# A change to a kernel

A Trainium2 kernel in Tile for eight cores. Each change is traced through the code before it is run; then its result is given, and at the end why.

## The inputs

From the reference program:

~~~python
D_MODEL = 1024
BATCH = 1
SEQ = 256
DEPTH = 1
HEAD_DIM = 64
SWA_Q_HEADS = 6
SWA_KV_HEADS = 2
SWA_WINDOW = 128
SWA_BLOCK = 128
MOBA_HEADS = 6
MOBA_BLOCK = 256
MOBA_TOPK = 3
MOBA_Q_CHUNK = 64
MEM_HEADS = 4
MEM_LEN = 256
N_BRANCH = 3
D_FF = 2816
LN_EPS = 1e-5
DN_ALPHA = (2 * DEPTH) ** 0.25
DN_BETA = (8 * DEPTH) ** -0.25
SWA_Q_W = SWA_Q_HEADS * HEAD_DIM
SWA_KV_W = SWA_KV_HEADS * HEAD_DIM
MOBA_W = MOBA_HEADS * HEAD_DIM
MEM_W = MEM_HEADS * HEAD_DIM
GATE_W = N_BRANCH * D_MODEL
IN_W = SWA_Q_W + 2 * SWA_KV_W + 3 * MOBA_W + MEM_W + GATE_W
kernel_name = 'hybrid_swa_moba_mem_macaron_deepnorm'
_drawn_inputs = setup_float32
def setup_float32(seed: int = 0) -> dict:
    key = jax.random.key(0)
    ks = jax.random.split(key, 24)
    f32 = jnp.float32
    def w(k, shape, fan_in, gain=1.0):
        return jax.random.normal(k, (DEPTH,) + shape, f32) * (gain * fan_in ** -0.5)
    def small(k, shape, s=0.02):
        return jax.random.normal(k, (DEPTH,) + shape, f32) * s
    return {
        'x': jax.random.normal(ks[0], (BATCH, SEQ, D_MODEL), f32),
        'mem': jax.random.normal(ks[1], (BATCH, MEM_LEN, D_MODEL), f32),
        'ffn1_w_gate': w(ks[2], (D_MODEL, D_FF), D_MODEL),
        'ffn1_w_up': w(ks[3], (D_MODEL, D_FF), D_MODEL),
        'ffn1_w_down': w(ks[4], (D_FF, D_MODEL), D_FF, DN_BETA),
        'ln1_g': 1.0 + small(ks[5], (D_MODEL,)),
        'ln1_b': small(ks[6], (D_MODEL,)),
        'w_in': w(ks[7], (D_MODEL, IN_W), D_MODEL),
        'b_in': small(ks[8], (IN_W,)),
        'attn_sinks': small(ks[9], (SWA_Q_HEADS,), 0.5),
        'w_mem_kv': w(ks[10], (D_MODEL, 2 * MEM_W), D_MODEL),
        'b_mem_kv': small(ks[11], (2 * MEM_W,)),
        'w_proj_swa': w(ks[12], (SWA_Q_W, D_MODEL), SWA_Q_W, DN_BETA),
        'w_proj_moba': w(ks[13], (MOBA_W, D_MODEL), MOBA_W, DN_BETA),
        'w_proj_mem': w(ks[14], (MEM_W, D_MODEL), MEM_W, DN_BETA),
        'w_out': w(ks[15], (D_MODEL, D_MODEL), D_MODEL, DN_BETA),
        'ln2_g': 1.0 + small(ks[16], (D_MODEL,)),
        'ln2_b': small(ks[17], (D_MODEL,)),
        'ffn2_w_gate': w(ks[18], (D_MODEL, D_FF), D_MODEL),
        'ffn2_w_up': w(ks[19], (D_MODEL, D_FF), D_MODEL),
        'ffn2_w_down': w(ks[20], (D_FF, D_MODEL), D_FF, DN_BETA),
        'ln3_g': 1.0 + small(ks[21], (D_MODEL,)),
        'ln3_b': small(ks[22], (D_MODEL,)),
    }
def setup_float32(seed=0):
    import zlib
    import numpy as np
    out = dict(_drawn_inputs(seed))
    spreads = {}
    factors = {'mem': 3.52,
     'b_in': 8.0,
     'attn_sinks': 64.0,
     'w_mem_kv': 3.406,
     'b_mem_kv': 26.915,
     'w_proj_mem': 3.377,
     'ln2_g': 2.836,
     'ln2_b': 2.837,
     'ln3_g': 7.582,
     'ln3_b': 7.794,
     'w_proj_swa': 6.004,
     'w_proj_moba': 4.859}
    for name, (base, spread) in spreads.items():
        noise = np.random.default_rng([zlib.crc32(name.encode()), seed]).standard_normal(out[name].shape)
        drawn = base * np.exp(spread * noise) if base else spread * noise
        out[name] = __import__('jax').numpy.asarray(drawn.astype(out[name].dtype))
    for name, factor in factors.items():
        out[name] = (out[name] * factor).astype(out[name].dtype)
    return out
def setup_inputs():
    return {k: jnp.asarray(v).astype(jnp.bfloat16) for k, v in setup_float32(0).items()}
~~~

## The kernel

This version passes the check below.

~~~python
from contextlib import ExitStack
import numpy as np
from concourse import mybir
import concourse.bass as bass
ALL = ("core_a", "core_b", "hbm")
F32 = mybir.dt.float32
BF16 = mybir.dt.bfloat16
I32 = mybir.dt.int32
ACT = mybir.ActivationFunctionType
OP = mybir.AluOpType
AX = mybir.AxisListType
GROUPS = [list(range(8))]
ALPHA = 2.0 ** 0.25
EPS = 1e-5
NEG = -1e30
def input_shard_spec():
    return {
        "ffn1_w_gate": (None, None, ALL),
        "ffn1_w_up": (None, None, ALL),
        "ffn1_w_down": (None, ALL, None),
        "ffn2_w_gate": (None, None, ALL),
        "ffn2_w_up": (None, None, ALL),
        "ffn2_w_down": (None, ALL, None),
        "w_proj_swa": (None, None, ALL),
        "w_proj_moba": (None, None, ALL),
        "w_proj_mem": (None, None, ALL),
        "w_out": (None, ALL, None),
    }
def core_tables():
    cols = np.zeros((8, 8), np.int32)
    vals = np.zeros((8, 8), np.float32)
    slope = [2.0 ** (-8.0 * (h + 1) / 6.0) for h in range(6)]
    for c in range(8):
        t, i = c // 3, c % 3
        if t == 0:
            q0, q1, k, v = 64 * i, 192 + 64 * i, 384, 512
            sl, lo, hi = (slope[i], slope[i + 3]), 0.0, 127.0
            s0, s1 = i, i + 3
        elif t == 1:
            q0, q1, k, v = 640 + 128 * i, 704 + 128 * i, 1024 + 128 * i, 1408 + 128 * i
            sl, lo, hi = (slope[2 * i], slope[2 * i + 1]), 0.0, 1e9
            s0, s1 = 2, 5
        else:
            q0, q1, k, v = 1792 + 128 * i, 1856 + 128 * i, 1280, 1664
            sl, lo, hi = (0.0, 0.0), -1e9, 1e9
            s0, s1 = 2, 5
        mem_off = 128 * i if t == 2 else 0
        cols[c] = [q0, q1, k, v, mem_off, s0, s1, 2048 + 128 * c]
        vals[c] = [sl[0], sl[1], lo, hi, 0.0, 0.0 if t == 2 else 1.0, 0.0 if t == 0 else -NEG, -1.0 if t == 0 else 0.0]
    return cols, vals
def kernel(tc, ins, outs):
    nc = tc.nc
    cols_np, vals_np = core_tables()
    cols_d = None
    vals_d = nc.inline_tensor(vals_np, name="core_vals")
    out = outs[0]
    sync_dep = mybir.DependencyInfo(mybir.DependencyClass.Sync, mybir.DependencyReason.DATA)
    class Index:
        def __init__(self, eng):
            self.eng = eng
            self.pid = eng.partition_id()
            self.on_mem = (self.pid + 2) // 8
            self.on_x = 1 - self.on_mem
        def col(self, j):
            vals = cols_np[:, j]
            e = int(vals[0])
            for m in range(1, 8):
                d = int(vals[m]) - int(vals[m - 1])
                if d:
                    e = ((self.pid + (8 - m)) // 8) * d + e
            return self.eng.snap(e, min_val=int(vals.min()), max_val=int(vals.max()))
    with tc.sbuf_pool(name="sb", bufs=1) as sb, tc.psum_pool(name="ps", bufs=7) as psp, tc.psum_pool(name="pw", bufs=1) as pwp, tc.sbuf_pool(name="wk", bufs=4) as wk, tc.manual_schedule(), ExitStack() as stack:
        V, A, G, T = nc.vector, nc.scalar, nc.gpsimd, nc.tensor
        def bank(shape, dtype=F32, name="bank"):
            return psp.tile(shape, dtype, name=name, tag="bank")
        def tile(shape, dtype, name):
            return sb.tile(shape, dtype, name=name)
        def load(dst, src, trigger=None, eng=None, **kw):
            i = (eng or nc.sync).dma_start(out=dst, in_=src, **kw)
            if trigger is not None:
                tc.add_manual_dep(i.ins, trigger.ins.name, sync_dep, reason="load follows the send")
        x_sb = tile([128, 2, 1024], BF16, "x_sb")
        for t in range(2):
            load(x_sb[:, t], ins["x"][0, 128 * t:128 * t + 128, :])
        def ffn_tiles(n):
            return [tile([128, 8, 352], BF16, f"wg{n}"), tile([128, 8, 352], BF16, f"wu{n}"), tile([128, 3, 1024], BF16, f"wd{n}")]
        def load_in(n, w, k, half, trigger=None):
            src = ins[f"ffn{n}_w_{('gate', 'up')[k]}"][0].rearrange("(j p) f -> p j f", p=128)
            load(w[k][:, 4 * half:4 * half + 4], src[:, 4 * half:4 * half + 4], trigger)
        def load_down(n, w, part, trigger=None):
            src = ins[f"ffn{n}_w_down"][0]
            if part == 0:
                load(w[2][:, 0:2], src[0:256].rearrange("(b p) d -> p b d", p=128), trigger)
            else:
                load(w[2][:96, 2], src[256:352], trigger)
        w1, w2 = ffn_tiles(1), ffn_tiles(2)
        for k, half in ((0, 0), (0, 1), (1, 0)):
            load_in(1, w1, k, half)
        warm = tile([128, 512], BF16, "warm")
        V.memset(warm[:], 0.0)
        ones = tile([128, 128], BF16, "ones")
        V.memset(ones[:], 1.0 / 1024.0)
        mean_col = tile([128, 1], BF16, "mean_col")
        V.memset(mean_col[:], 1.0 / 128.0)
        eps16 = tile([128, 1], F32, "eps16")
        V.memset(eps16[:], 16.0 * EPS)
        mem_sb = tile([128, 2, 1024], BF16, "mem_sb")
        ident1 = tile([128, 130], BF16, "ident1")
        ident = ident1[:, 0:128]
        V.memset(ident1[:, 128:129], 1.0)
        V.memset(ident1[:, 129:130], -1.0)
        G.memset(ident[:], 0.0)
        G.affine_select(out=ident[:], in_=ident[:], compare_op=OP.not_equal, fill=1.0, base=0, pattern=[[-1, 128]], channel_multiplier=1)
        rcvs = [[tile([128, 8, 64], BF16, f"rcv{n}_{k}") for k in range(4)] for n in (1, 2, 3)]
        gath1 = [tile([128, 2, 8, 64], BF16, f"gath1_{k}") for k in range(4)]
        gath2 = [tile([128, 1, 8, 64], BF16, f"gath2_{k}") for k in range(4)]
        gsts = [tile([128, 8, 48], F32, f"gst{n}") for n in (1, 2)]
        og = [tile([128, 8, 128], BF16, f"og{t}") for t in range(2)]
        zgt = tile([128, 8, 256], BF16, "zg")
        zg = [zgt[32 * j:32 * j + 32] for j in range(4)]
        received = [r[:] for rs in rcvs for r in rs] + [g_[:, 0] for g_ in gath1 + gath2] + [g_[:] for g_ in gsts + og] + zg
        cc = stack.enter_context(tc.collective(replica_groups=GROUPS, shared_outs=received, sems=len(received)))
        pp = Index(G)
        cv = tile([128, 8], F32, "cv")
        load(cv[:], vals_d[bass.ds(pp.pid, 1), :].broadcast_to([128, 8]), eng=G)
        sink = tile([128, 2], BF16, "sink")
        for h in range(2):
            load(sink[:, h:h + 1], ins["attn_sinks"][0:1, bass.ds(pp.col(5 + h), 1)].broadcast_to([128, 1]), eng=G)
        dist = tile([128, 2, 256], F32, "dist")
        G.iota(dist[:], pattern=[[128, 2], [-1, 256]], base=0, channel_multiplier=1, allow_small_or_imprecise_dtypes=True)
        lnr1 = tile([16, 128], BF16, "lnr1")
        lnr2 = tile([32, 128], BF16, "lnr2")
        for i, s_ in enumerate("gb"):
            load(lnr1[8 * i:8 * i + 8], ins[f"ln1_{s_}"][0].rearrange("(j p) -> j p", p=128), eng=A)
        corr = tile([128, 384], BF16, "corr")
        corrg = tile([128, 384], BF16, "corrg")
        corr2 = [tile([128, 384], BF16, f"corr2{k}") for k in range(2)]
        for b_ in (corrg, corr2[0], corr2[1]):
            V.memset(b_[:], 0.0)
        brow = tile([33, 384], BF16, "brow")
        browg = tile([33, 384], BF16, "browg")
        for b_ in (brow, browg, corr):
            V.memset(b_[:], 0.0)
        stats = [tile([128, 48], F32, f"stat{n}") for n in (1, 2)]
        for st_ in stats:
            V.memset(st_[:], 0.0)
            V.memset(st_[0:2, 32:48].bitcast(BF16), 1.0)
        gb1, gb2 = tile([128, 8, 33], BF16, "gb1"), tile([128, 8, 33], BF16, "gb2")
        for g_ in (gb1, gb2):
            V.memset(g_[:], 0.0)
        b_in, b_mkv = ins["b_in"][0], ins["b_mem_kv"][0]
        rows = lambda ap: ap.unsqueeze(0)
        q0, q1, kc, vc, mo, gc = (pp.col(j) for j in (0, 1, 2, 3, 4, 7))
        load(brow[0:1, 0:64], rows(b_in[bass.ds(q0, 64)]), eng=G)
        load(brow[0:1, 64:128], rows(b_in[bass.ds(q1, 64)]), eng=G)
        load(brow[0:1, 128:256], rows(b_in[bass.ds(kc, 128)]), eng=G, cond=pp.on_x)
        load(brow[0:1, 256:384], rows(b_in[bass.ds(vc, 128)]), eng=G, cond=pp.on_x)
        load(brow[1:2, 128:256], rows(b_mkv[bass.ds(mo, 128)]), eng=G, cond=pp.on_mem)
        load(brow[1:2, 256:384], rows(b_mkv[bass.ds(mo + 256, 128)]), eng=G, cond=pp.on_mem)
        load(browg[0:1].rearrange("o (b n) -> o b n", b=3), rows(b_in[bass.ds(gc, 2176)].rearrange("(b n) -> b n", n=128)[0::8]), eng=G)
        sp = Index(nc.sync)
        V.memset(mem_sb[:], 0.0)
        load_in(1, w1, 1, 1)
        for i, n in enumerate("23"):
            for k, s_ in enumerate("gb"):
                r0 = 16 * i + 8 * k
                load(lnr2[r0:r0 + 8], ins[f"ln{n}_{s_}"][0].rearrange("(j p) -> j p", p=128))
        for part in range(2):
            load_down(1, w1, part)
        for t in range(2):
            load(mem_sb[:, t], ins["mem"][0, 128 * t:128 * t + 128, :], cond=sp.on_mem)
        off = [sp.col(j) if j not in (5, 6) else None for j in range(8)]
        w_in = ins["w_in"][0].rearrange("(j p) n -> p j n", p=128)
        w_mkv = ins["w_mem_kv"][0].rearrange("(j p) n -> p j n", p=128)
        wq = tile([128, 8, 128], BF16, "wq")
        wkv = [tile([128, 2 * 8 * 128], BF16, f"wkv{c}") for c in range(2)]
        wgt = tile([128, 8, 384], BF16, "wgt")
        wpr = tile([128, 8, 128], BF16, "wpr")
        wo = tile([128, 1024], BF16, "wo")
        def load_kv(c, trigger=None, parts=1):
            dst = wkv[c][:].rearrange("p (a j n) -> p a j n", a=2, j=8)
            for q in range(parts):
                js = slice(q * 8 // parts, (q + 1) * 8 // parts)
                load(dst[:, 0, js], w_in[:, js, bass.ds(off[2 + c], 128)], trigger, cond=sp.on_x)
                load(dst[:, 1, js], w_mkv[:, js, bass.ds(off[4] + 256 * c, 128)], trigger, cond=sp.on_mem)
                trigger = None
        for h in range(2):
            load(wq[:, :, 64 * h:64 * h + 64], w_in[:, :, bass.ds(off[h], 64)])
        load_kv(0)
        te = Index(T)
        sel = T.snap(te.on_mem, min_val=0, max_val=1)
        selw = T.snap(te.on_mem * 1024, min_val=0, max_val=1024)
        wps = pwp.tile([128, 512], F32, name="wps")
        def keep_warm(n):
            for _ in range(n):
                T.matmul(wps[:], lhsT=warm[:, 0:128], rhs=warm[:], start=True, stop=True)
        A.preload_act_table_set("exp_and_others")
        def transposes(src, t, j0, n):
            pt = bank([128, n, 128], BF16)
            for j in range(n):
                c = 128 * (j0 + j)
                T.transpose(pt[:, j], src[:, t, c:c + 128], ident[:])
            return pt
        def fm(fb):
            return min(128, 352 - 128 * fb)
        def mm_in(dst, w, fb, rhs, js, stop=True):
            m = fm(fb)
            for j in js:
                T.matmul(dst[:m], lhsT=w[:, j, 128 * fb:128 * fb + m], rhs=rhs(j), start=j == 0, stop=stop and j == 7, skip_group_check=True)
        def down(w, hT, groups, n, rstd=None, between=()):
            parts = [tile([128, 8, 2, 32], BF16, f"part{n}_{k}") for k in range(4)]
            def mm(pd, js, fbs):
                for p, j in zip(pd, js):
                    for fb in fbs:
                        m = fm(fb)
                        T.matmul(p[:], lhsT=w[2][:m, fb, 128 * j:128 * j + 128], rhs=hT[:m, fb], start=fb == 0, stop=fb == 2, skip_group_check=True)
            early = 2 if n == 3 else 1
            pds = [[bank([128, 256]) for _ in range(2)] for _ in range(early)]
            for i in range(early):
                mm(pds[i], groups[i], (0, 1))
            for i in range(4):
                if i < early:
                    pd = pds[i]
                    mm(pd, groups[i], (2,))
                else:
                    pd = [bank([128, 256]) for _ in range(2)]
                    mm(pd, groups[i], (0, 1, 2))
                evac(parts[i], pd, rstd)
                if i < len(between):
                    between[i]()
            return parts
        def evac(part, pd, rstd=None, share=False):
            for e in range(2):
                s = pd[e][:].rearrange("p (s t) -> p s t", t=32)
                if rstd is not None and share and e == 1:
                    raw = wk.tile([128, 256], F32, name="pre")
                    A.activation(raw[:], pd[e][:], ACT.Copy)
                    G.tensor_tensor(part[:, :, e], raw[:].rearrange("p (s t) -> p s t", t=32), rstd, OP.mult)
                elif rstd is not None:
                    V.tensor_tensor(part[:, :, e], s, rstd, OP.mult)
                elif e == 0:
                    V.tensor_copy(part[:, :, e], s)
                else:
                    A.activation(part[:, :, e], s, ACT.Copy)
        sem_at = [0]
        def exchange(dsts, srcs, pattern, kind):
            trigs, incs = [], []
            sems = cc.sems[sem_at[0]:sem_at[0] + len(dsts)]
            sem_at[0] += len(dsts)
            for d, s, sem in zip(dsts, srcs, sems):
                incs.append(cc.remote_dma_broadcast_einops(d, s, remote_sem=sem, **{kind: pattern}))
                trigs.append(cc.last_trigger)
            for d, inc, sem in zip(dsts, incs, sems):
                cc.wait_inc(sem, inc, acquire=[d])
            return trigs
        def reduce_send(parts, n):
            rcv = rcvs[n - 1]
            trigs = exchange([r[:] for r in rcv], [p[:].rearrange("p s j t -> p s (j t)") for p in parts], "R p S f -> S p R f", "rearrange")
            return rcv, trigs
        def split(r32, n):
            hi, lo = tile([128, 8, 32], BF16, f"hi{n}"), tile([128, 8, 32], BF16, f"lo{n}")
            G.tensor_copy(hi[:], r32[:])
            G.tensor_tensor(lo[:], r32[:], hi[:], OP.subtract)
            return hi, lo
        def reduce_gather(rcv, res, g, scale, n, gath, fill, tail=None, tail2=None):
            sg = g
            yy = tile([128, 8, 2, 32], BF16, f"yy{n}")
            ygs, accs = [], []
            for k in range(4):
                acc = bank([128, 2, 32])
                accs.append(acc)
                js = slice(2 * k, 2 * k + 2)
                for i, r_ in enumerate(res):
                    T.matmul(acc[:], lhsT=ident[:], rhs=r_[:, js], start=i == 0, stop=False)
                for r in range(8):
                    T.matmul(acc[:], lhsT=ident[:], rhs=rcv[k][:, r], start=False, stop=r == 7)
                fill(k)
                yg = tile([128, 2, 32], BF16, f"yg{n}_{k}")
                ygs.append(yg)
                for first in ((True, False) if k == 0 else (False, True)):
                    if first:
                        V.tensor_tensor(yg[:], acc[:], sg[:, js].unsqueeze(2).broadcast_to([128, 2, 32]), OP.mult)
                    else:
                        V.tensor_scalar_mul(yy[:, js, 0], acc[:], scale)
                A.activation(yy[:, js, 1], yy[:, js, 0], ACT.Square)
            trigs = exchange([t_[:, 0] for t_ in gath], [y[:].rearrange("p j t -> p (j t)") for y in ygs], "R p f -> S p R f", "repeat")
            yf = tile([128, 8, 32], F32, f"yf{n}")
            for k in range(4):
                A.activation(yf[:, 2 * k:2 * k + 2], accs[k][:], ACT.Copy, scale=scale)
            if tail is not None:
                tail()
            st = bank([128, 2, 32])
            for j in range(8):
                T.matmul(st[:], lhsT=ones[:], rhs=yy[:, j], start=j == 0, stop=j == 7)
            if tail2 is not None:
                tail2()
            m2 = tile([128, 32], F32, f"m2{n}")
            mean = tile([128, 32], F32, f"mean{n}")
            var = tile([128, 32], F32, f"var{n}")
            stat = stats[n - 1]
            A.activation(m2[:], st[:, 0], ACT.Square)
            V.scalar_tensor_tensor(var[:], st[:, 1], EPS, m2[:], OP.add, OP.subtract)
            V.tensor_copy(mean[:], st[:, 0])
            V.tensor_scalar_mul(stat[32:33, 32:48].bitcast(BF16), mean[32:33], -1.0)
            A.activation(stat[:, 0:32], var[:], ACT.Abs_reciprocal_sqrt)
            V.tensor_tensor(stat[0:1, 32:48].bitcast(BF16), var[0:1], stat[0:1, 0:32], OP.mult)
            gst = gsts[n - 1]
            (ts,) = exchange([gst[:]], [stat[:]], "R p f -> S p R f", "repeat")
            return gst, (yf, mean, stat), trigs, ts
        def normalized(parts_, n, lnT, o):
            yf, mean, stat = parts_
            xn = tile([128, 8, 32], F32, f"xn{n}")
            bc = lambda ap: ap.unsqueeze(1).broadcast_to([128, 8, 32])
            bj = lambda ap: ap.unsqueeze(2).broadcast_to([128, 8, 32])
            G.tensor_tensor(xn[:], yf[:], bc(mean[:]), OP.subtract)
            G.tensor_tensor(xn[:], xn[:], bc(stat[:, 0:32]), OP.mult)
            G.tensor_tensor(xn[:], xn[:], bj(lnT[:, o:o + 8]), OP.mult)
            G.tensor_tensor(xn[:], xn[:], bj(lnT[:, o + 8:o + 16]), OP.add)
            return xn
        keep_warm(3)
        xT = tile([128, 8, 256], BF16, "xT")
        for t in range(2):
            for half in range(2):
                for q in range(2):
                    o = 4 * half + 2 * q
                    pt = transposes(x_sb, t, o, 2)
                    dst = xT[:, o:o + 2, 128 * t:128 * t + 128]
                    if q:
                        A.activation(dst, pt[:], ACT.Copy)
                    else:
                        V.tensor_copy(dst, pt[:])
        rhs0 = lambda j: xT[:, j]
        g1 = [bank([128, 256]) for _ in range(3)]
        hT1 = tile([128, 3, 256], BF16, "hT1")
        for half in range(2):
            for fb in range(3):
                mm_in(g1[fb], w1[0], fb, rhs0, range(4 * half, 4 * half + 4))
        bad = tile([128, 2, 256], F32, "bad")
        bad2 = tile([128, 2, 256], F32, "bad2")
        abias = tile([128, 2, 2, 256], F32, "abias")
        S = tile([128, 2, 2, 257], F32, "S")
        V.tensor_scalar(bad[:], dist[:], cv[:, 2:3], -NEG, OP.is_lt, OP.mult)
        V.tensor_scalar(bad2[:], dist[:], cv[:, 3:4], -NEG, OP.is_gt, OP.mult)
        V.tensor_tensor(bad[:], bad[:], bad2[:], OP.add)
        def mask_bias(t, h):
            V.scalar_tensor_tensor(abias[:, h, t], dist[:, t], cv[:, h:h + 1], bad[:, t], OP.mult, OP.add)
        def mask_sinks():
            for h in range(2):
                for t in range(2):
                    V.scalar_tensor_tensor(S[:, h, t, 256:257], sink[:, h:h + 1], cv[:, 7:8], cv[:, 6:7], OP.mult, OP.add)
        fx, nfx = cv[:, 5:6], tile([128, 1], F32, "nfx")
        V.tensor_scalar(nfx[:], fx, -1.0, 1.0, OP.mult, OP.add)
        def act_h(hT, fb, g, u):
            m = fm(fb)
            th = wk.tile([128, 256], F32, name="th")
            a = wk.tile([128, 256], F32, name="a")
            A.activation(th[:m], g[:m], ACT.Tanh, scale=0.5)
            V.scalar_tensor_tensor(a[:m], th[:m], 1.0, g[:m], OP.add, OP.mult)
            return lambda: V.tensor_tensor(hT[:m, fb], a[:m], u[:m], OP.mult)
        u1 = [bank([128, 256]) for _ in range(3)]
        fin = [act_h(hT1, fb, g1[fb], u1[fb]) for fb in range(3)]
        A.preload_act_table_set("abs_reciprocal_sqrt_and_small")
        for fb in range(3):
            mm_in(u1[fb], w1[1], fb, rhs0, range(4))
        pln = bank([128, 64], BF16)
        T.transpose(pln[:, 0:16], lnr1[:], ident[:16, :16])
        ln1T = tile([128, 16], BF16, "ln1T")
        V.tensor_copy(ln1T[:], pln[:, 0:16])
        pln2 = bank([128, 32], BF16)
        T.transpose(pln2[:], lnr2[:], ident[:32, :32])
        ln23 = tile([128, 32], BF16, "ln23")
        V.tensor_copy(ln23[:], pln2[:])
        def gb_fill(dst, lnT):
            for s_ in range(2):
                V.tensor_copy(dst[:, :, 32 - 32 * s_], lnT[:, 8 * s_:8 * s_ + 8])
        gb_fill(gb1, ln1T)
        gb_fill(gb2, ln23)
        sg1, sg2 = tile([128, 8], F32, "sg1"), tile([128, 8], F32, "sg2")
        V.tensor_scalar_mul(sg1[:], ln1T[:, 0:8], 0.25)
        V.tensor_scalar_mul(sg2[:], ln23[:, 0:8], 0.5)
        for fb in range(3):
            mm_in(u1[fb], w1[1], fb, rhs0, range(4, 8))
            fin[fb]()
        res0 = tile([128, 8, 32], F32, "res0")
        G.tensor_scalar_mul(res0[:], xT[:, :, bass.ds(pp.pid * 32, 32)], ALPHA / 0.25)
        res0 = split(res0, 0)
        pairs = [(0, 1), (2, 3), (4, 5), (6, 7)]
        mask_bias(0, 0)
        part1 = down(w1, hT1, pairs, 1, None, [lambda t=t, h=h: mask_bias(t, h) for t, h in ((0, 1), (1, 0), (1, 1))])
        rcv1, trigs = reduce_send(part1, 1)
        first_sends = trigs
        for half in range(2):
            for t in range(2):
                pt = transposes(mem_sb, t, 4 * half, 4)
                for k2 in range(2):
                    dst = gath1[2 * half + k2][:, 1, 4 * t:4 * t + 4].rearrange("p r (e t) -> p e r t", e=2)
                    s = pt[:, 2 * k2:2 * k2 + 2].rearrange("p e (r t) -> p e r t", t=32)
                    if k2:
                        A.activation(dst, s, ACT.Copy)
                    else:
                        V.tensor_copy(dst, s)
        def load_gate(j, trigger=None):
            load(wgt[:, j].rearrange("p (b n) -> p b n", b=3), w_in[:, j, bass.ds(off[7], 2176)].rearrange("p (b n) -> p b n", n=128)[:, 0::8], trigger)
        pcor = bank([33, 256])
        def pcor_out(n):
            return wps[:33, 256:384] if n == 2 else pcor[:, 128 * n:128 * n + 128]
        def pcor_mm(n, first):
            for j in range(8):
                w = wkv_at(j, n - 1) if n else wq[:, j]
                T.matmul(pcor_out(n), lhsT=gb1[:, j], rhs=w, start=(first or n == 2) and j == 0, stop=j == 7, skip_group_check=True)
        wkv_at = lambda j, c: wkv[c][:, bass.ds(selw + 128 * j, 128)]
        def fill1(k):
            pass
        gst1, own1, trigs, ts = reduce_gather(rcv1, res0, sg1, 0.25, 1, gath1, fill1, None, lambda: (pcor_mm(0, True), pcor_mm(1, False)))
        load_gate(0, trigs[0])
        load_kv(1, trigs[3])
        for j in range(1, 8):
            load_gate(j)
        for h in range(2):
            load(wpr[64 * h:64 * h + 64, 0:3], ins["w_proj_swa"][0, 192 * h:192 * h + 192].rearrange("(i p) n -> p i n", p=64))
        load(wpr[:, 3:6], ins["w_proj_moba"][0].rearrange("(i p) n -> p i n", p=128))
        load(wpr[:, 6:8], ins["w_proj_mem"][0].rearrange("(i p) n -> p i n", p=128))
        load(wo[:], ins["w_out"][0])
        load_in(2, w2, 0, 0)
        A.preload_act_table_set("exp_and_others")
        pq, pk, pv = bank([128, 256]), bank([128, 256]), bank([128, 2, 136])
        def rhs1(j, dyn=False):
            g = gath1[j // 2][:].rearrange("p a r (e t) -> p a e r t", e=2)
            return g[:, bass.ds(sel, 1), j % 2] if dyn else g[:, 0, j % 2]
        rrows1 = gst1[:, :, 32:48].bitcast(BF16)
        rstd1 = gst1[:, :, 0:32]
        V.tensor_tensor(corr[:33, 0:128], pcor[:, 0:128], brow[:, 0:128], OP.add)
        def kv_row(n):
            c = slice(128 * n, 128 * n + 128)
            V.scalar_tensor_tensor(corr[:33, c], pcor_out(n), fx[:33], brow[:, c], OP.mult, OP.add)
        selp = G.snap(pp.on_mem, min_val=0, max_val=1)
        rv = tile([128, 256], BF16, "rv")
        rs = [tile([128, 256], BF16, f"rs{i}") for i in range(2)]
        xv = tile([128, 8, 256], BF16, "xv")
        for k in range(4):
            for e in range(2):
                G.tensor_copy(xv[:, 2 * k + e].rearrange("p (r t) -> p r t", t=32), gath1[k][:, bass.ds(selp, 1), :, 32 * e:32 * e + 32])
        G.tensor_copy(rv[:].rearrange("p (r t) -> p r t", t=32), rrows1)
        r3 = [r_[:].rearrange("p (r t) -> p r t", t=32) for r_ in rs]
        G.tensor_copy(r3[0], rstd1)
        G.tensor_tensor(r3[1], rstd1, r3[0], OP.subtract)
        def qkv(n, js):
            for j in js:
                w = wkv_at(j, n - 1) if n else wq[:, j]
                T.matmul((pq, pk, pv)[n][:], lhsT=w, rhs=rhs1(j, n > 0), start=j == 0, stop=False, skip_group_check=True)
        def tok_v():
            for j in range(8):
                for t in range(2):
                    T.matmul(pv[:, t, 0:128], lhsT=xv[:, j, 128 * t:128 * t + 128], rhs=wkv_at(j, 1), start=j == 0 and t == 0, stop=False, skip_group_check=True)
        def tok_v_fin():
            for t in range(2):
                T.matmul(pv[:, t, 0:128], lhsT=rv[:, 128 * t:128 * t + 128], rhs=corr[:, 256:384], start=False, stop=True, skip_group_check=True)
        def qkv_fin(n):
            T.matmul((pq, pk, pv)[n][:], lhsT=corr[:, 128 * n:128 * n + 128], rhs=rrows1, start=False, stop=True, skip_group_check=True)
        kv_row(1)
        mask_sinks()
        for k in range(4):
            for n in (1, 0):
                qkv(n, (2 * k, 2 * k + 1))
                if k == 3:
                    qkv_fin(n)
        v3 = lambda ap: ap.rearrange("p (r t) -> p r t", t=32)
        rkv = tile([128, 256], F32, "rkv")
        V.tensor_scalar(v3(rkv[:]), rstd1, fx, nfx[:], OP.mult, OP.add)
        qT = tile([128, 256], BF16, "qT")
        kT = tile([128, 256], BF16, "kT")
        V.tensor_tensor(kT[:], pk[:], rkv[:], OP.mult)
        for t in range(2):
            c = slice(128 * t, 128 * t + 128)
            V.scalar_tensor_tensor(v3(qT[:, c]), v3(pq[:, c]), -0.125, rstd1[:, 4 * t:4 * t + 4], OP.mult, OP.mult)
        xn1 = normalized(own1, 1, ln1T, 0)
        def gate_chunk(j):
            for b, dst in enumerate(pgs):
                T.matmul(dst, lhsT=wgt[:, j, 128 * b:128 * b + 128], rhs=rhs1(j), start=b != 1 and j == 0, stop=False, skip_group_check=True)
        def gate_rows():
            for j in range(8):
                for b in range(3):
                    T.matmul(pcg[:, b], lhsT=wgt[:, j, 128 * b:128 * b + 128], rhs=gb1[:, j, 0:33:32], start=b == 0 and j == 0, stop=j == 7, skip_group_check=True)
            V.tensor_copy(pcgt[:, :, 0:33:32], pcg)
        def gate_rows_fin():
            for b in range(3):
                T.transpose(pcr[:, 128 * b:128 * b + 128], pcgt[:, b], ident[:])
            V.tensor_tensor(corrg[:33], pcr, browg[:], OP.add)
        def gate_fin(dst, b, last):
            T.matmul(dst, lhsT=corrg[:, 128 * b:128 * b + 128], rhs=rrows1, start=False, stop=last, skip_group_check=True)
        pg01, pg2 = bank([128, 2, 256]), bank([128, 256])
        pgs = [pg01[:, 0], pg01[:, 1], pg2[:]]
        pcr = wps[:33, 64:256].bitcast(BF16)
        pcg = wps[:, 0:6].rearrange("p (b s) -> p b s", b=3)
        pcgt = tile([128, 3, 33], BF16, "pcgt")
        V.memset(pcgt[:], 0.0)
        gate_chunk(0)
        units = [(t, h) for t in range(2) for h in range(2)]
        s_ps = {}
        sbk = [bank([128, 2, 256]) for _ in range(2)]
        for t, h in units:
            hp = slice(64 * h, 64 * h + 64)
            T.matmul(sbk[h][:, t], lhsT=qT[hp, 128 * t:128 * t + 128], rhs=kT[hp], start=True, stop=True)
            s_ps[t, h] = sbk[h][:, t]
        Ps, diags = {}, {}
        def ttr(t, h):
            nm = wk.tile([128, 1], F32, name="nm")
            V.tensor_tensor_reduce(out=S[:, h, t, 0:256], in0=s_ps[t, h], in1=abias[:, h, t], scale=1.0, scalar=S[:, h, t, 256:257], op0=OP.add, op1=OP.min, accum_out=nm[:])
            P = wk.tile([128, 257], BF16, name="P")
            den = wk.tile([128, 1], F32, name="den")
            A.activation(P[:], S[:, h, t], ACT.Exp, bias=nm[:], scale=-1.0, accum_out=den[:])
            Ps[t, h] = (P, den)
        def diag(t, h):
            rd = wk.tile([128, 1], F32, name="rd")
            V.reciprocal(rd[:], Ps[t, h][1][:])
            d = wk.tile([128, 128], BF16, name="diag")
            V.tensor_scalar(d[:], ident[:], rd[:], None, OP.mult)
            diags[t, h] = d
        ttr(0, 0)
        ttr(0, 1)
        ttr(1, 0)
        pcor_mm(2, False)
        kv_row(2)
        ttr(1, 1)
        tok_v()
        prc = wps[:, 0:2]
        for t in range(2):
            for i in range(2):
                T.matmul(prc[:, t:t + 1], lhsT=rs[i][:, 128 * t:128 * t + 128], rhs=mean_col[:], start=t == 0 and i == 0, stop=i == 1, skip_group_check=True)
        gate_chunk(1)
        rcol = tile([128, 2], F32, "rcol")
        V.tensor_scalar(rcol[:], prc, fx, nfx[:], OP.mult, OP.add)
        diag(0, 0)
        diag(0, 1)
        diag(1, 0)
        diag(1, 1)
        def pt_mm(t):
            ppt = [b_[:, 0:256].rearrange("p (h n) -> p h n", h=2) if t == 0 else b_[:, 0].rearrange("p (h n) -> p h n", h=2) for b_ in ((pq, pk) if t == 0 else sbk)]
            for h in range(2):
                for kt in range(2):
                    T.matmul(ppt[kt][:, h], lhsT=Ps[t, h][0][:, 128 * kt:128 * kt + 128], rhs=diags[t, h][:], start=True, stop=True)
            return ppt
        def pt_evac(t, ppt):
            PT = wk.tile([128, 2, 2, 128], BF16, name="PT")
            V.tensor_copy(PT[:, 0], ppt[0])
            A.activation(PT[:, 1], ppt[1], ACT.Copy)
            return PT
        pvo = bank([128, 256])
        po = pvo[:, 0:256].rearrange("p (t n) -> p t n", t=2)
        def pv_mm(t, PT):
            for h in range(2):
                hp = slice(64 * h, 64 * h + 64)
                for kt in range(2):
                    T.matmul(po[hp, t], lhsT=v[:, kt, hp], rhs=PT[:, kt, h], start=kt == 0, stop=kt == 1)
            oT = wk.tile([128, 128], BF16, name="oT")
            V.tensor_copy(oT[:], po[:, t])
            return oT
        tok_v_fin()
        v = tile([128, 2, 128], BF16, "v")
        for t in range(2):
            A.activation(v[:, t], pv[:, t, 0:128], ACT.Copy, scale=rcol[:, t:t + 1])
        gate_chunk(2)
        ppt0 = pt_mm(0)
        PT0 = pt_evac(0, ppt0)
        gate_chunk(3)
        ppt1 = pt_mm(1)
        PT1 = pt_evac(1, ppt1)
        gate_chunk(4)
        oT0 = pv_mm(0, PT0)
        gate_chunk(5)
        oT1 = pv_mm(1, PT1)
        gate_rows()
        gate_chunk(6)
        gate_rows_fin()
        gate_chunk(7)
        trigs_o = exchange([o_[:] for o_ in og], [oT0[:], oT1[:]], "R p f -> S p R f", "repeat")
        load_in(2, w2, 0, 1, trigs_o[0])
        for half in range(2):
            load_in(2, w2, 1, half)
        gt = tile([128, 3, 256], F32, "gt")
        pgs = [pg01[:, 0], pg01[:, 1], pg2[:]]
        for b in range(3):
            gate_fin(pgs[b], b, b > 0)
        pre = tile([128, 3, 256], F32, "pre3")
        for t in range(2):
            c = slice(128 * t, 128 * t + 128)
            for bs in (slice(0, 2), slice(2, 3)):
                src = pg01[:, :, c] if bs.start == 0 else pg2[:, c].unsqueeze(1)
                n = bs.stop - bs.start
                q4 = lambda ap: ap.rearrange("p b (r t) -> p b r t", t=32)
                V.tensor_tensor(q4(pre[:, bs, c]), q4(src), rstd1[:, 4 * t:4 * t + 4].unsqueeze(1).broadcast_to([128, n, 4, 32]), OP.mult)
                A.activation(gt[:, bs, c], pre[:, bs, c], ACT.Tanh, scale=0.5)
        res1 = tile([128, 8, 32], F32, "res1")
        G.tensor_scalar_mul(res1[:], xn1[:], ALPHA / 0.5)
        res1 = split(res1, 1)
        pcs = [None, None]
        def ffn_corr(k, js):
            if js[0] == 0:
                pcs[k] = bank([33, 352])
            for j in js:
                T.matmul(pcs[k][:], lhsT=gb2[:, j], rhs=w2[k][:, j], start=j == 0, stop=j == 7)
        def ffn_corr_evac(k):
            A.activation(corr2[k][:33, 0:352], pcs[k][:], ACT.Copy)
        part2 = [tile([128, 8, 2, 32], BF16, f"parto_{k}") for k in range(4)]
        pys = []
        mixes = []
        for t in range(2):
            py = bank([128, 3, 128])
            for b, (lo, hi) in enumerate(((0, 3), (3, 6), (6, 8))):
                for r in range(lo, hi):
                    T.matmul(py[:, b], lhsT=wpr[:, r], rhs=og[t][:, r], start=r == 0, stop=r == 7, skip_group_check=True)
            mixb = wk.tile([128, 3, 128], BF16, name="mixb")
            mix = wk.tile([128, 128], BF16, name="mix")
            gts = gt[:, :, 128 * t:128 * t + 128]
            V.scalar_tensor_tensor(mixb[:, 0:2], gts[:, 0:2], 1.0, py[:, 0:2], OP.add, OP.mult)
            V.scalar_tensor_tensor(mixb[:, 2], gts[:, 2], 1.0, py[:, 2], OP.add, OP.mult)
            V.tensor_tensor(mix[:], mixb[:, 0], mixb[:, 1], OP.add)
            V.tensor_tensor(mix[:], mix[:], mixb[:, 2], OP.add)
            mixes.append(mix)
        ffn_corr(0, range(4))
        for t in range(2):
            for k in range(4):
                pd = bank([128, 2, 128])
                for e in range(2):
                    j = 2 * k + e
                    T.matmul(pd[:, e], lhsT=wo[:, 128 * j:128 * j + 128], rhs=mixes[t][:], start=True, stop=True)
                s = pd[:].rearrange("p e (s t) -> p s e t", t=32)
                dst = part2[k][:, 4 * t:4 * t + 4]
                if k % 2 == 0 and t == 1:
                    V.tensor_copy(dst, s)
                else:
                    A.activation(dst, s, ACT.Copy)
        A.preload_act_table_set("abs_reciprocal_sqrt_and_small")
        rcv2, trigs = reduce_send(part2, 2)
        ffn_corr(0, range(4, 8))
        ffn_corr_evac(0)
        ffn_corr(1, range(4))
        l3x = tile([128, 2, 2, 4, 32], BF16, "l3x")
        for s_ in range(2):
            src = ln23[:, 16 + 8 * s_:24 + 8 * s_].rearrange("p (a b) -> p b a", b=2)
            for jh in range(2):
                V.tensor_copy(l3x[:, s_, jh], src[:, jh].unsqueeze(2).broadcast_to([128, 4, 32]))
        etok = tile([32, 4, 32], BF16, "etok")
        V.tensor_copy(etok[:], ident[:32, 0:32].unsqueeze(1).broadcast_to([32, 4, 32]))
        gst2, own2, trigs, ts = reduce_gather(rcv2, res1, sg2, 0.5, 2, gath2, fill1, lambda: ffn_corr(1, range(4, 8)))
        ffn_corr_evac(1)
        load_down(2, w2, 0, ts)
        load_down(2, w2, 1)
        A.preload_act_table_set("exp_and_others")
        rrows2 = gst2[:, :, 32:48].bitcast(BF16)
        rstd2 = gst2[:, :, 0:32]
        def rhs2(j):
            return gath2[j // 2][:, 0].rearrange("p r (e t) -> p e r t", e=2)[:, j % 2]
        g2 = [bank([128, 256]) for _ in range(3)]
        u2 = [bank([128, 256]) for _ in range(3)]
        hT2 = tile([128, 3, 256], BF16, "hT2")
        for k in range(2):
            for fb in range(3):
                for w, dst in ((w2[0], g2[fb]), (w2[1], u2[fb])):
                    mm_in(dst, w, fb, rhs2, (2 * k, 2 * k + 1), stop=False)
        xn2 = normalized(own2, 2, ln23, 0)
        x2s = tile([128, 2, 4, 32], BF16, "x2s")
        G.tensor_scalar_mul(x2s[:].rearrange("p b a t -> p a b t"), xn2[:].rearrange("p (a b) t -> p a b t", b=2), 4.0 * ALPHA)
        def finish(n, fb):
            dst, m = (g2, u2)[n][fb], fm(fb)
            mm_in(dst, w2[n], fb, rhs2, range(4, 8), stop=False)
            T.matmul(dst[:m], lhsT=corr2[n][:, 128 * fb:128 * fb + m], rhs=rrows2, start=False, stop=True, skip_group_check=True)
        act = {}
        def act_g(fb):
            m = fm(fb)
            gn = wk.tile([128, 256], F32, name="gn")
            gr = wk.tile([128, 256], F32, name="gr")
            th = wk.tile([128, 256], F32, name="th")
            V.tensor_tensor(v3(gn[:m]), v3(g2[fb][:m]), rstd2[:m], OP.mult)
            A.activation(th[:m], gn[:m], ACT.Tanh, scale=0.5)
            act[fb] = gr, th, gn
        def act_a(fb):
            m = fm(fb)
            gr, th, gn = act[fb]
            V.scalar_tensor_tensor(gr[:m], th[:m], 1.0, gn[:m], OP.add, OP.mult)
        def act_u(fb):
            m = fm(fb)
            gr, th, gn = act[fb]
            V.tensor_tensor(hT2[:m, fb], gr[:m], u2[fb][:m], OP.mult)
        finish(0, 0)
        finish(0, 1)
        act_g(0)
        finish(1, 0)
        act_g(1)
        act_a(0)
        act_u(0)
        finish(0, 2)
        finish(1, 1)
        act_a(1)
        act_g(2)
        act_u(1)
        finish(1, 2)
        A.preload_act_table_set("abs_reciprocal_sqrt_and_small")
        act_a(2)
        act_u(2)
        quads = [(0, 2), (4, 6), (1, 3), (5, 7)]
        part3 = down(w2, hT2, quads, 3, rstd2)
        rcv3, trigs = reduce_send(part3, 3)
        pl3 = bank([128, 2, 2, 128])
        for s_ in range(2):
            for jh in range(2):
                T.matmul(pl3[:, s_, jh], lhsT=l3x[:, s_, jh].rearrange("p a t -> p (a t)"), rhs=ident[:], start=True, stop=True)
        gb3 = tile([128, 2, 256], F32, "gb3")
        A.activation(gb3[:], pl3[:].rearrange("p s a n -> p s (a n)"), ACT.Copy)
        pblk = bank([128, 128])
        T.matmul(pblk[:], lhsT=etok[:].rearrange("p a t -> p (a t)"), rhs=etok[:].rearrange("p a t -> p (a t)"), start=True, stop=True)
        blk = tile([128, 128], F32, "blk")
        A.activation(blk[:], pblk[:], ACT.Copy, scale=1.0 / 1024.0)
        acc3 = [bank([128, 130]) for _ in range(2)]
        for jh in range(2):
            T.matmul(acc3[jh][:], lhsT=x2s[:, jh].rearrange("p a t -> p (a t)"), rhs=ident1[:], start=True, stop=False, skip_group_check=True)
        yg3 = tile([128, 256], F32, "yg3")
        st3 = bank([128, 3])
        sums = tile([128, 2, 3], F32, "sums")
        sq = tile([128, 2, 128], F32, "sq")
        for jh in range(2):
            for half in range(2):
                k = 2 * jh + half
                hp = slice(64 * half, 64 * half + 64)
                for r in range(8):
                    T.matmul(acc3[jh][hp], lhsT=rcv3[k][:, r], rhs=ident1[:], start=False, stop=half == 1 and r == 7, skip_group_check=True)
            A.activation(sq[:, jh], acc3[jh][:, 0:128], ACT.Square, accum_out=sums[:, jh, 2:3])
            A.activation(sums[:, jh, 0:2], acc3[jh][:, 128:130], ACT.Copy)
            V.tensor_tensor(yg3[:, 128 * jh:128 * jh + 128], acc3[jh][:, 0:128], gb3[:, 0, 128 * jh:128 * jh + 128], OP.mult)
        T.matmul(st3[:], lhsT=blk[:], rhs=sums[:, 0], start=True, stop=False)
        T.matmul(st3[:], lhsT=blk[:], rhs=sums[:, 1], start=False, stop=True)
        ms = tile([128, 3], F32, "ms")
        V.tensor_copy(ms[:], st3[:])
        var3 = tile([128, 1], F32, "var3")
        V.scalar_tensor_tensor(var3[:], ms[:, 0:1], ms[:, 1:2], ms[:, 2:3], OP.mult, OP.add)
        cen = tile([128, 256], F32, "cen")
        V.scalar_tensor_tensor(cen[:], gb3[:, 0], ms[:, 1:2], yg3[:], OP.mult, OP.add)
        rstd3 = tile([128, 1], F32, "rstd3")
        A.activation(rstd3[:], var3[:], ACT.Abs_reciprocal_sqrt, bias=eps16[:])
        z = tile([128, 256], BF16, "z")
        V.scalar_tensor_tensor(z[:], cen[:], rstd3[:], gb3[:, 1], OP.mult, OP.add)
        exchange(zg, [z[32 * j:32 * j + 32] for j in range(4)], "R p f -> S p R f", "repeat")
        o4 = out[0].rearrange("(r t) (j c) -> j t r c", t=32, j=4)
        for j in range(4):
            (nc.sync, nc.scalar)[j % 2].dma_start(out=o4[j], in_=zg[j])
~~~

## The check

Each version is built for the chip and then run in the instruction-level simulator with its race detector on. The run must end, and the outputs must be finite and agree with the reference within bounds. A version can fail by a data race, a semaphore race, a deadlock, NaN or inf, wrong values, a read of memory that it has not written, or a refusal by the build. The simulator fills memory that was never written with NaN and refuses most reads of bytes that still belong to an earlier tile. Tile gives a tile its slot at its first write; tiles of one tag take their slots in the order in which the code first writes them, while other ready work may be reordered; a deadlock over slots is found when the kernel is built. The race detector takes semaphore waits and drains, with what follows from them, as order. Queue order serves between TensorE's matmuls and transposes, except in the row-tile case below; on another engine it does not order a compute instruction's write after an earlier compute instruction's read, whatever the distance. It also counts as data races, when nothing orders them, two engines on one PSUM bank and 32-partition quadrant, reads included; two matmuls from different row tiles of one tiling mode into one bank and quadrant; and two Pool instructions in which different Q7 cores both read or both write the same 16 partitions, the cores being counted from each operand's start partition. A wait on an engine's compute instruction covers its earlier compute instructions. Most reads of SBUF or PSUM bytes last written under another tensor's name are refused, padding included.

## Change 1, to the kernel above

~~~diff
--- before.py
+++ after.py
@@ -500,8 +500,8 @@
         sbk = [bank([128, 2, 256]) for _ in range(2)]
         for t, h in units:
             hp = slice(64 * h, 64 * h + 64)
-            T.matmul(sbk[h][:, t], lhsT=qT[hp, 128 * t:128 * t + 128], rhs=kT[hp], start=True, stop=True)
-            s_ps[t, h] = sbk[h][:, t]
+            T.matmul(sbk[t][:, h], lhsT=qT[hp, 128 * t:128 * t + 128], rhs=kT[hp], start=True, stop=True)
+            s_ps[t, h] = sbk[t][:, h]
         Ps, diags = {}, {}
         def ttr(t, h):
             nm = wk.tile([128, 1], F32, name="nm")
@@ -510,12 +510,16 @@
             den = wk.tile([128, 1], F32, name="den")
             A.activation(P[:], S[:, h, t], ACT.Exp, bias=nm[:], scale=-1.0, accum_out=den[:])
             Ps[t, h] = (P, den)
-        def diag(t, h):
-            rd = wk.tile([128, 1], F32, name="rd")
-            V.reciprocal(rd[:], Ps[t, h][1][:])
-            d = wk.tile([128, 128], BF16, name="diag")
-            V.tensor_scalar(d[:], ident[:], rd[:], None, OP.mult)
-            diags[t, h] = d
+        def diag_pair(t):
+            rds = []
+            for h in range(2):
+                rd = wk.tile([128, 1], F32, name="rd")
+                V.reciprocal(rd[:], Ps[t, h][1][:])
+                rds.append(rd)
+            for h in range(2):
+                d = wk.tile([128, 128], BF16, name="diag")
+                V.tensor_scalar(d[:], ident[:], rds[h][:], None, OP.mult)
+                diags[t, h] = d
         ttr(0, 0)
         ttr(0, 1)
         ttr(1, 0)
@@ -528,12 +532,10 @@
             for i in range(2):
                 T.matmul(prc[:, t:t + 1], lhsT=rs[i][:, 128 * t:128 * t + 128], rhs=mean_col[:], start=t == 0 and i == 0, stop=i == 1, skip_group_check=True)
         gate_chunk(1)
+        diag_pair(0)
         rcol = tile([128, 2], F32, "rcol")
         V.tensor_scalar(rcol[:], prc, fx, nfx[:], OP.mult, OP.add)
-        diag(0, 0)
-        diag(0, 1)
-        diag(1, 0)
-        diag(1, 1)
+        diag_pair(1)
         def pt_mm(t):
             ppt = [b_[:, 0:256].rearrange("p (h n) -> p h n", h=2) if t == 0 else b_[:, 0].rearrange("p (h n) -> p h n", h=2) for b_ in ((pq, pk) if t == 0 else sbk)]
             for h in range(2):
@@ -601,6 +603,22 @@
                 T.matmul(pcs[k][:], lhsT=gb2[:, j], rhs=w2[k][:, j], start=j == 0, stop=j == 7)
         def ffn_corr_evac(k):
             A.activation(corr2[k][:33, 0:352], pcs[k][:], ACT.Copy)
+        pfcs = tile([128, 3, 33], BF16, "pfcs")
+        V.memset(pfcs[:], 0.0)
+        def up_cols():
+            pfc = bank([128, 3, 2])
+            for fb in range(3):
+                m = fm(fb)
+                for j in range(8):
+                    T.matmul(pfc[:m, fb], lhsT=w2[1][:, j, 128 * fb:128 * fb + m], rhs=gb2[:, j, 0:33:32], start=fb == 0 and j == 0, stop=j == 7, skip_group_check=True)
+            V.tensor_copy(pfcs[:, 0:2, 0:33:32], pfc[:, 0:2])
+            V.tensor_copy(pfcs[:96, 2, 0:33:32], pfc[:96, 2])
+        def up_rows():
+            pfr = bank([33, 384], BF16)
+            for fb in range(3):
+                m = fm(fb)
+                T.transpose(pfr[:, 128 * fb:128 * fb + m], pfcs[:m, fb], ident[:m, :m])
+            pcs[1] = pfr[:, 0:352]
         part2 = [tile([128, 8, 2, 32], BF16, f"parto_{k}") for k in range(4)]
         pys = []
         mixes = []
@@ -634,7 +652,7 @@
         rcv2, trigs = reduce_send(part2, 2)
         ffn_corr(0, range(4, 8))
         ffn_corr_evac(0)
-        ffn_corr(1, range(4))
+        up_cols()
         l3x = tile([128, 2, 2, 4, 32], BF16, "l3x")
         for s_ in range(2):
             src = ln23[:, 16 + 8 * s_:24 + 8 * s_].rearrange("p (a b) -> p b a", b=2)
@@ -642,7 +660,7 @@
                 V.tensor_copy(l3x[:, s_, jh], src[:, jh].unsqueeze(2).broadcast_to([128, 4, 32]))
         etok = tile([32, 4, 32], BF16, "etok")
         V.tensor_copy(etok[:], ident[:32, 0:32].unsqueeze(1).broadcast_to([32, 4, 32]))
-        gst2, own2, trigs, ts = reduce_gather(rcv2, res1, sg2, 0.5, 2, gath2, fill1, lambda: ffn_corr(1, range(4, 8)))
+        gst2, own2, trigs, ts = reduce_gather(rcv2, res1, sg2, 0.5, 2, gath2, fill1, up_rows)
         ffn_corr_evac(1)
         load_down(2, w2, 0, ts)
         load_down(2, w2, 1)
~~~

### Trace

1. The hunks, in order.
 - Hunk 1: the score matmuls write `sbk[t][:, h]` in place of `sbk[h][:, t]`, and `s_ps` follows. This touches two `bank` tiles of [128, 2, 256] F32, 2 KiB per partition, one PSUM bank each.
 - Hunk 2: `diag` becomes `diag_pair(t)`, with both reciprocals first and then both scalings. Tags are `rd` and `diag` in `wk`, bufs=4.
 - Hunk 3: `diag_pair(0)` moves before `rcol`, and `diag_pair(1)` stays after it.
 - Hunk 4: new `pfcs` [128, 3, 33] BF16, `up_cols` (bank `pfc` [128, 3, 2]) and `up_rows` (bank `pfr` [33, 384] BF16, then `pcs[1]`).
 - Hunks 5 and 6: `ffn_corr(1, range(4))` becomes `up_cols()`, and the tail becomes `up_rows`.

2. The score loop by hand. `units` is (0,0), (0,1), (1,0), (1,1), and `hp = slice(64 * h, 64 * h + 64)`.
 - Trip 1: `lhsT=qT[0:64, 0:128]`, `rhs=kT[0:64]`, output `sbk[0][:, 0]`, bytes 0 to 1023 of its bank, partitions 0 to 127.
 - Trip 2: `lhsT=qT[64:128, 0:128]`, `rhs=kT[64:128]`, output `sbk[0][:, 1]`, bytes 1024 to 2047 of the same bank, partitions 0 to 127.
 - Trip 3: partitions 0 to 63 into `sbk[1][:, 0]`.
 - Trip 4: partitions 64 to 127 into `sbk[1][:, 1]`.
 In the old text, trips 1 and 3 (rows 0 to 63) shared `sbk[0]` and trips 2 and 4 (rows 64 to 127) shared `sbk[1]`. Each bank therefore met only one row tile.

3. Is anything between trips 1 and 2 that orders them? Both contract 64 rows, one from row start 0 and the other from 64, so they are different row tiles of one tiling mode. The row position follows from where the operands start in SBUF. The Trainium skill's page on PSUM says that different row tiles may not access the same bank at the same time, that the ISA does not restrict this, and that software must synchronise them. It reports collision errors or silently wrong sums for such writes into one bank × quadrant.
 The two matmuls are adjacent on the TensorE queue, both with `start=True, stop=True`, and nothing on another engine stands between them. `qT` is written by two V instructions, for t=0 and t=1. Trips 1 and 2 both read the t=0 columns, so trip 2 has no fresh semaphore to wait on, and a wait on V would not cover trip 1 in any case. The framework gives two TensorE instructions queue order only, and across row tiles that does not suffice. The column halves are disjoint, but the rule is per bank and quadrant, and all four quadrants are shared. The pair is unordered.
 Trips 3 and 4 repeat this in `sbk[1]`. No reader lies between the writes, since the first `ttr` comes after the loop.

4. Does `start=True` in trip 2 damage trip 1's values as well? It clears the bits of the bank, not the data, and trip 1 does not accumulate. The values would stand if the writes landed separately, so the fault is the unordered write pair and not the flag.

5. Later users of `sbk`. `ttr(0, 0)` reads `sbk[0][:, 0]` and `ttr(0, 1)` reads `sbk[0][:, 1]`. `ttr(1, 0)` and `ttr(1, 1)` read `sbk[1]`. `pt_mm(1)` rewrites `b_[:, 0]` of both banks after `diags[1, h]`, which depends on every `ttr` of t=1. The `ttr` of t=0 come earlier on V, and a wait covers an engine's earlier instructions. Its matmuls contract all 128 partitions, so they bring no new row tile. This closes at `lhsT=Ps[t, h][0][:, 128 * kt:128 * kt + 128]`.

6. `diag_pair`: `rd` is first written in the order (0,0), (0,1), (1,0), (1,1), four tiles in four slots, and `diag` likewise. `diag_pair(0)` needs `den` of t=0, which `ttr` produced. `diag_pair(1)` runs before `pt_mm(1)` uses it. `rcol` is now behind four V instructions that do not depend on it. No value changes.

7. `up_cols`. With fb=0, m=128 and j=0, `start` clears the bank over all quadrants. fb=1 begins without `start` and finds clear bits in its columns, so it overwrites. fb=2 has m=96 and covers three whole quadrants, also clear. Each output is [m, 2] F32, 8 bytes per fb. Is any partition read that was not written? The copies take `pfc[:, 0:2]` in full and `pfc[:96, 2]`, exactly the written part. `pfcs` is zeroed first by `V.memset(pfcs[:], 0.0)`, so columns 1 to 31 and partitions 96 to 127 of block 2 are defined. All the contractions are over 128 rows from partition 0.

8. `up_rows`. Transposes of `pfcs[:m, fb]` ([m, 33]) give [33, m] in `pfr`, columns 0 to 127, 128 to 255 and 256 to 351. The runs are even and BF16 matches the input dtype. The row positions all start at partition 0. `ffn_corr_evac(1)` reads `pcs[1]` as [33, 352], all of it written. Row 0 comes from `gb2[..., 0]` and row 32 from `gb2[..., 32]`, the order `ffn_corr` gave. Before, F32 sums were rounded to BF16 in `corr2`; now they are rounded in `pfcs` and the transpose carries them unchanged, so the result is the same.

9. Bank slots. Where `pcs[1]`, four `acc` and `st` stood, there are now `pfc`, four `acc`, `pfr` and `st`. `pfc` is released after its two V copies, and `pfr` after `ffn_corr_evac(1)`, which waits on nothing later than its transposes. Seven slots hold `pfc`, four `acc`, `pfr` and `st` even if none were released early, provided the older banks drain, and their readers precede. No cycle appears. SBUF grows by 198 bytes per partition before padding.

10. Weighing. The new correction path closes on its memset and on matching ranges. The score loop does not close: in both `sbk[0]` and `sbk[1]`, adjacent matmuls from row tiles at 0 and 64 write one bank and the same four quadrants with no semaphore between them. It holds on every schedule, because TensorE alone issues both. Nothing earlier in the run fails, and the build has no stated rule against the pair. The forecast is a data race reported at the score matmuls.

Verdict before the run: it fails with a data race (chance of passing: 4 in 100).

### Result

The version failed with a data race.

~~~text
concourse.bass_interp.WorkerRaceCondition: Worker process crashed during simulation: 1 (exit code 1), 2 (exit code 1), 3 (exit code 1), 4 (exit code 1), 5 (exit code 1), 6 (exit code 1), 7 (exit code 1), 8 (exit code 1)
Worker 1 raised bass_rust.PsumBankConflict: PSUM bank conflict (core 0): PE WRITE(bank_643) and the earlier PE WRITE(bank_643) both use PSUM bank 5, partitions 0-31, and nothing orders them: the earlier instruction is PE instruction #390 and engine PE is only synchronized with PE instructions through #382. PSUM collision: two Tensor Engine matmuls from different row tiles (stationary operands at SBUF partitions 0 and 64, tiling mode 64x128) write the same PSUM bank quadrant (partitions 0-127 and 0-127) without ordering. The PE array runs different row tiles of one tiling mode concurrently; on  [cut]
Prior Instruction I-645 :  PE Matmult out=[dt.float32@bank_643_set:[[512, 128], [1, 256]]] in=[dt.bfloat16@kT_627_set:[[256, 64], [1, 256]], dt.bfloat16@qT_626_set:[[256, 64], [1, 128]]] start_tensor_calc=True stop_tensor_calc=True tile_size=(64, 128) tile_position=(0, 0) ldweights=False  layer=timed_kernel
Current Instruction I-646 :  PE Matmult out=[dt.float32@bank_643_set+256:[[512, 128], [1, 256]]] in=[dt.bfloat16@kT_627_set+16384:[[256, 64], [1, 256]], dt.bfloat16@qT_626_set+16384:[[256, 64], [1, 128]]] start_tensor_calc=True stop_tensor_calc=True tile_size=(64, 128) tile_position=(64, 0) ldweights=False  update:S[PE_88]+=5 layer=timed_kernel
Prior Instruction Traceback:
File "kernel.py", line 503, in kernel
T.matmul(sbk[t][:, h], lhsT=qT[hp, 128 * t:128 * t + 128], rhs=kT[hp], start=True, stop=True)
~~~

## Trying a fix

Step 3 of the trace found this fault: I-645 and I-646 are its trips 1 and 2, writing bank_643 (`sbk[0]`) at offsets 0 and 256 from row tiles 0 and 64. Seven live `bank` tiles leave no separate banks, so each bank must keep one `h`. The message is cut.

~~~diff
--- before.py
+++ after.py
@@ -501,6 +501,6 @@
         for t, h in units:
             hp = slice(64 * h, 64 * h + 64)
-            T.matmul(sbk[t][:, h], lhsT=qT[hp, 128 * t:128 * t + 128], rhs=kT[hp], start=True, stop=True)
-            s_ps[t, h] = sbk[t][:, h]
+            T.matmul(sbk[h][:, t], lhsT=qT[hp, 128 * t:128 * t + 128], rhs=kT[hp], start=True, stop=True)
+            s_ps[t, h] = sbk[h][:, t]
         Ps, diags = {}, {}
         def ttr(t, h):
~~~

`sbk[0]` now takes only rows 0 to 63 and `sbk[1]` only rows 64 to 127, so queue order serves within each bank. `pt_mm(1)` still follows every `ttr`. The remaining risk is the part not yet reached: the reads and writes of `pfc` and `pfr`, and the 96-row transpose. Their ranges are written before they are read, at most six of the seven banks of step 9 need be live together, and `pcg` and `pcr` already use the same pattern. A pass is likely. Chance of passing: 93 in 100.

The patched version passed the check.

The run confirms that grouping by `h` cures the fault, and the rest of the change passes with it; the patched version was not run on a chip. It gives up hunk 1. "each bank must keep one `h`" is too strong, since a semaphore wait between the two row tiles would also serve. "takes only rows 0 to 63" holds for the score matmuls: `pt_mm(1)` later writes both banks from 128 rows. No other place needs mending.

## Why change 1 failed

The rule that decides stands in the check's text and in the Trainium skill's PSUM page: different row tiles of one tiling mode may not access one bank and quadrant at once, disjoint columns included, and queue order does not serve between them. Before the change `sbk[h][:, t]` protected these lines, since both score matmuls of a bank contracted the same 64 rows. A chip would be harmed too: the page measures error 1004 at four or more fp32 columns per matmul, and each of these writes 256.

The trace in hindsight. The forecast was right, and by the true cause. Step 3 decided it, and step 4 rightly kept the flag out of it. The run stopped at trips 1 and 2; trips 3 and 4 in `sbk[1]` follow by the same code but were not reached.

Step 9 counts rightly: `pcs[1]`, four `acc` and `st` took six banks, and `pfc`, four `acc`, `pfr` and `st` take seven if none is released early, equal to `bufs=7`. Its clause that `ffn_corr_evac(1)` "waits on nothing later than its transposes" holds for its operands only: in code order it stands on the Scalar queue behind `A.activation(m2[:], st[:, 0], ACT.Square)`, which reads `st`, written after the transposes. This makes no cycle, since `st` does not need the slot of `pfr`.

The patched version keeps `diag_pair`, `up_cols` and `up_rows` and passes, so the expectation of steps 6 to 9 that these parts bring no fault is borne out, in the simulator.

To carry over. When a change re-indexes which PSUM tile each matmul of a loop writes, list the operands' start partitions per bank: matmuls from different row tiles of one tiling mode, here rows 0 to 63 and rows 64 to 127, must not share a bank and quadrant without a wait or an explicit drain between them, even at disjoint columns.
